# A change to a kernel

A Trainium2 kernel in raw Bass. Each change is traced through the code before it is run; then its result is given, and at the end why.

## The inputs

From the reference program:

~~~python
D_MODEL = 1024
BATCH = 1
SEQ = 256
DEPTH = 1
N_META = 16
EPS = 1e-6
MLA_HEADS = 8
Q_LORA = 384
KV_LORA = 256
QK_NOPE = 64
QK_ROPE = 32
V_DIM = 64
ROPE_BASE = 10000.0
Q_BLOCK = 128
LRU_WIDTH = D_MODEL
LRU_BLOCKS = 8
LRU_BW = LRU_WIDTH // LRU_BLOCKS
CONV_WIDTH = 4
LRU_C = 8.0
N_EXPERTS = 32
TOP_K = 4
D_FF = D_MODEL
SWIGLU_ALPHA = 1.702
SWIGLU_LIMIT = 7.0
EXPERT_BLOCK = 128
OFF_CQ = 0
OFF_CKV = OFF_CQ + Q_LORA
OFF_KR = OFF_CKV + KV_LORA
OFF_RX = OFF_KR + QK_ROPE
OFF_RG = OFF_RX + LRU_WIDTH
OFF_GATE = OFF_RG + LRU_WIDTH
D_IN = OFF_GATE + 2 * D_MODEL
kernel_name = 'hybrid_mla_rglru_moe_meta'
_drawn_inputs = setup_inputs
def setup_inputs(seed: int = 0) -> dict:
    key = jax.random.key(seed)
    ks = jax.random.split(key, 32)
    f32 = jnp.float32
    def nrm(k, shape, scale):
        return jax.random.normal(k, shape, f32) * scale
    def gain(k, shape):
        return 1.0 + 0.01 * jax.random.normal(k, shape, f32)
    L = DEPTH
    a0 = jax.random.uniform(ks[13], (L, LRU_WIDTH), f32, 0.9, 0.999)
    return {
        'x': nrm(ks[0], (BATCH, SEQ, D_MODEL), 1.0),
        'meta_tokens': nrm(ks[1], (N_META, D_MODEL), 1.0),
        'norm_mix_g': gain(ks[2], (L, D_MODEL)),
        'w_in': nrm(ks[3], (L, D_MODEL, D_IN), D_MODEL ** -0.5),
        'b_gate': nrm(ks[4], (L, 2 * D_MODEL), 0.02),
        'q_norm_g': gain(ks[5], (L, Q_LORA)),
        'w_uq': nrm(ks[6], (L, Q_LORA, MLA_HEADS * (QK_NOPE + QK_ROPE)), Q_LORA ** -0.5),
        'kv_norm_g': gain(ks[7], (L, KV_LORA)),
        'w_ukv': nrm(ks[8], (L, KV_LORA, MLA_HEADS * (QK_NOPE + V_DIM)), KV_LORA ** -0.5),
        'w_ao': nrm(ks[9], (L, MLA_HEADS * V_DIM, D_MODEL), (MLA_HEADS * V_DIM) ** -0.5),
        'conv_w': nrm(ks[10], (L, CONV_WIDTH, LRU_WIDTH), CONV_WIDTH ** -0.5),
        'conv_b': nrm(ks[11], (L, LRU_WIDTH), 0.02),
        'w_rg_a': nrm(ks[12], (L, LRU_BLOCKS, LRU_BW, LRU_BW), LRU_BW ** -0.5),
        'b_rg_a': nrm(ks[14], (L, LRU_WIDTH), 0.02),
        'w_rg_x': nrm(ks[15], (L, LRU_BLOCKS, LRU_BW, LRU_BW), LRU_BW ** -0.5),
        'b_rg_x': nrm(ks[16], (L, LRU_WIDTH), 0.02),
        'rg_lambda': jnp.log(a0) - jnp.log1p(-a0),
        'w_ro': nrm(ks[17], (L, LRU_WIDTH, D_MODEL), LRU_WIDTH ** -0.5),
        'w_out': nrm(ks[18], (L, D_MODEL, D_MODEL), D_MODEL ** -0.5),
        'norm_ffn_g': gain(ks[19], (L, D_MODEL)),
        'w_router': nrm(ks[20], (L, D_MODEL, N_EXPERTS), D_MODEL ** -0.5),
        'b_router': nrm(ks[21], (L, N_EXPERTS), 0.01),
        'w_up': nrm(ks[22], (L, N_EXPERTS, D_MODEL, 2 * D_FF), D_MODEL ** -0.5),
        'b_up': nrm(ks[23], (L, N_EXPERTS, 2 * D_FF), 0.02),
        'w_down': nrm(ks[24], (L, N_EXPERTS, D_FF, D_MODEL), D_FF ** -0.5),
        'b_down': nrm(ks[25], (L, N_EXPERTS, D_MODEL), 0.02),
        'norm_final_g': gain(ks[26], (D_MODEL,)),
    }
def setup_inputs(seed=0):
    import zlib
    import numpy as np
    out = dict(_drawn_inputs(seed))
    spreads = {}
    factors = {'b_gate': 3.245,
     'q_norm_g': 4.503,
     'kv_norm_g': 3.686,
     'b_rg_a': 33.802,
     'b_rg_x': 13.977,
     'b_up': 5.218,
     'b_down': 20.99,
     'norm_final_g': 176.431,
     'conv_b': 3.084,
     'norm_ffn_g': 3.097,
     'b_router': 4.33}
    for name, (base, spread) in spreads.items():
        noise = np.random.default_rng([zlib.crc32(name.encode()), seed]).standard_normal(out[name].shape)
        drawn = base * np.exp(spread * noise) if base else spread * noise
        out[name] = __import__('jax').numpy.asarray(drawn.astype(out[name].dtype))
    for name, factor in factors.items():
        out[name] = (out[name] * factor).astype(out[name].dtype)
    return out
~~~

## The kernel

This version passes the check below. Parts that the changes do not touch are left out, as marked.

~~~python
import math
from contextlib import ExitStack
import numpy as np
import concourse.bass as bass
from concourse import mybir
F32 = mybir.dt.float32
I32 = mybir.dt.int32
ALU = mybir.AluOpType
ACT = mybir.ActivationFunctionType
AX_X = mybir.AxisListType.X
P = 128
D = 1024
N_META = 16
SEQ = 256
T = SEQ + N_META
EPS = 1e-6
HEADS = 8
Q_LORA, KV_LORA = 384, 256
NOPE, ROPE, VD = 64, 32, 64
QD = NOPE + ROPE
ROPE_BASE = 10000.0
CONV = 4
LRU_C = 8.0
E = 32
TOP_K = 4
F = 1024
ALPHA, LIMIT = 1.702, 7.0
OFF_CQ = 0
OFF_CKV = OFF_CQ + Q_LORA
OFF_KR = OFF_CKV + KV_LORA
OFF_RX = OFF_KR + ROPE
OFF_RG = OFF_RX + D
OFF_GATE = OFF_RG + D
KT = D // P
QT = Q_LORA // P
KVT = KV_LORA // P
TT = SEQ // P
SCALE = (NOPE + ROPE) ** -0.5
GELU_C = math.sqrt(2.0 / math.pi)
MASKED = -3.0e38
SLOTS = 16
SLOT = 2048
CAP = 64
BLOCKS = SEQ // CAP
UNROLL = 4
GROUPS = E // UNROLL
PER_EXPERT = 12
NCOL = E * BLOCKS + UNROLL
VEC_ROWS = [("norm_mix_g", 8), ("q_norm_g", 3), ("kv_norm_g", 2), ("b_gate", 16), ("conv_w", 32),
            ("conv_b", 8), ("b_rg_a", 8), ("b_rg_x", 8), ("rg_lambda", 8)]
VEC_AT = {}
# ... lines 52 to 55 left out
NVEC = _n
CA = {}
# ... lines 58 to 61 left out
NCA = _n
CB = {}
# ... lines 64 to 67 left out
NCB = _n
def constants():
# ... lines 70 to 82 left out
    a[NOPE:QD, slice(*CA["cos"])] = np.tile(np.cos(ang).astype(np.float32).T, (2, 1))
    a[NOPE:QD, slice(*CA["sin"])] = np.tile(np.sin(ang).astype(np.float32).T, (2, 1))
# ... lines 85 to 91 left out
def mixer_loads():
    loads = [("in", 0, 256), ("in", 256, 256), ("in", 512, 160), ("in", OFF_RX, 256), ("in", OFF_RG, 256),
             ("uq", 0, 384), ("uq", 384, 384), ("ukv", 0, 1024), ("gates", 0, 2)]
    for p in range(1, 4):
        loads += [("in", OFF_RX + 256 * p, 256), ("in", OFF_RG + 256 * p, 256), ("gates", 2 * p, 2)]
    for p in range(4):
        loads += [("in", OFF_GATE + D + 256 * p, 256), ("ro", 256 * p, 256)]
    for h in range(2):
        loads += [("in", OFF_GATE + 512 * h, 256), ("in", OFF_GATE + 512 * h + 256, 256), ("ao", 512 * h, 512)]
    loads += [("out", 2 * r, 2) for r in range(4)]
    return loads
LOADS = mixer_loads()
M0 = len(LOADS)
def layer(nc, x_in, meta_in, vec_in, ca_in, cb_in, w_in, w_uq, w_ukv, w_ao, w_rg_a, w_rg_x, w_ro, w_out,
          norm_ffn_g, w_router, b_router, w_up, b_up, w_down, b_down, norm_final_g, out):
    with ExitStack() as ctx:
        def sb(name, shape, dt=F32):
            return ctx.enter_context(nc.sbuf_tensor(name, shape, dt))
        def sem(name):
            return ctx.enter_context(nc.semaphore(name))
        ring = sb("ring", [P, SLOTS, SLOT])
        X = sb("X", [P, TT, D])
        ca = sb("ca", [P, NCA])
        vec = sb("vec", [P, NVEC])
        small = sb("small", [P, 160])
        WORK = 16800
        work = sb("work", [P, WORK])
        ps = ctx.enter_context(nc.psum_tensor("ps", [P, 8, 512], F32))
        at = [0]
        def view(n, start=None):
            a = at[0] if start is None else start
            if start is None:
                at[0] += n
            assert a + n <= WORK, (a, n)
            return work[:, a:a + n]
        xnT = view(KT * T).rearrange("p (k t) -> p k t", k=KT)
        qh = view(HEADS * SEQ).rearrange("p (h t) -> p h t", h=HEADS)
# ... lines 129 to 131 left out
        cq = view(QT * SEQ).rearrange("p (k t) -> p k t", k=QT)
# ... lines 133 to 146 left out
        PT = view(2 * 384, cq_at).rearrange("p (b k q) -> p b k q", b=2, k=3)
        S = view(2 * T, ckv_at).rearrange("p (b t) -> p b t", b=2)
        xs = view(3 * D, rg_at).rearrange("p (k d) -> p k d", k=3)
        metab = view(D, rg_at + 3 * D)
# ... lines 151 to 156 left out
        vec_rows = view(P, q_at)[0:NVEC, :]
# ... lines 158 to 194 left out
        ident = ca[:, slice(*CA["ident"])]
        ones = ca[:, slice(*CA["ones"])]
        maskc = ca[:, slice(*CA["mask"])]
        rotm = ca[NOPE:QD, slice(*CA["rot"])]
# ... lines 199 to 204 left out
        def v(name, i):
            c = VEC_AT[name] + i
            return vec[:, c:c + 1]
        sm_n = [0]
        def col(n):
            a = sm_n[0]
            sm_n[0] += n
            assert sm_n[0] <= 160
            return small[:, a:a + n]
        hc2 = col(8)
        hc = col(8)
        nhc = col(8)
        hba = col(8)
        hbx = col(8)
        hbg = col(16)
        sp = col(32)
        ssx = col(3)
        rsx = col(3)
        mx = col(2)
        nmx = col(2)
        sm = col(2)
        rsm = col(2)
        ss2 = col(2)
# ... lines 228 to 235 left out
        const_in, vec_in_s, x_in0, x_in1, meta_in_s, moe_in = (sem(n) for n in
                                                         ("const_in", "vec_in_s", "x_in0", "x_in1", "meta_in_s", "moe_in"))
        slot_loaded = [sem(f"slot_loaded{s}") for s in range(SLOTS)]
        weights_used = sem("weights_used")
        dve_chain, act_chain = sem("dve_chain"), sem("act_chain")
        vecT_done, vec_ready, softplus_in, sp_exp = sem("vecT_done"), sem("vec_ready"), sem("softplus_in"), sem("sp_exp")
        x_sumsq, x_var, x_std, x0_sumsq, x0_var, x0_std, x0s_ready, x1s_ready, ms_ready, ident_in = (sem(n) for n in
            ("x_sumsq", "x_var", "x_std", "x0_sumsq", "x0_var", "x0_std", "x0s_ready", "x1s_ready", "ms_ready", "ident_in"))
        proj_done, proj_read = sem("proj_done"), sem("proj_read")
        lora_sq, lora_sum, lora_var, lora_std, lora_ready = (sem(n) for n in
                                                             ("lora_sq", "lora_sum", "lora_var", "lora_std", "lora_ready"))
        krot_done, qrot_done, rope_ready, rope_read = (sem(n) for n in
                                                       ("krot_done", "qrot_done", "rope_ready", "rope_read"))
        scores_done, rowmax_ready, exp_done, probs_ready = (sem(n) for n in
                                                            ("scores_done", "rowmax_ready", "exp_done", "probs_ready"))
# ... lines 251 to 268 left out
        f_sumsq, f_var, f_std, fin_ready, out_stored = (sem(n) for n in
                                                        ("f_sumsq", "f_var", "f_std", "fin_ready", "out_stored"))
        xn2T_ready2, y_zeroed, bdn_in, gfin_in, out_done, lru_tanh, last_added, last_scat, xs_read, ssx_set, hc_ready, lin_ready = (sem(n) for n in
            ("xn2T_ready2", "y_zeroed", "bdn_in", "gfin_in", "out_done", "lru_tanh", "last_added", "last_scat", "xs_read", "ssx_set", "hc_ready", "lin_ready"))
        block = ctx.enter_context(nc.Block())
        jobs = []
        jobs += [("xT", i) for i in range(KT)]
        jobs += [("cq", i) for i in range(QT)] + [("ckv", i) for i in range(KVT)] + [("kr", 0)]
        jobs += [("rx", 0), ("rx", 1), ("rg", 0), ("rg", 1)]
        jobs += [("q", h) for h in range(HEADS)] + [("k", h) for h in range(HEADS)] + [("v", i) for i in range(3)]
        jobs += [("ra", 0), ("ra", 1), ("ri", 0), ("ri", 1)]
        for p in range(1, 4):
            for kinds in (("rx", "rg"), ("ra", "ri")):
                jobs += [(kind, i) for kind in kinds for i in (2 * p, 2 * p + 1)]
        jobs += [("gr", i) for i in range(8)] + [("ga", i) for i in range(8)]
        JOB = {job: n for n, job in enumerate(jobs)}
        UNITS = [(h, b) for h in range(HEADS) for b in range(TT)]
        NU = len(UNITS)
        step_after = {}
        hosts = [(kind, i) for p in range(1, 4) for kind in ("rx", "rg") for i in (2 * p, 2 * p + 1)]
        hosts = hosts[1:] + [("gr", i) for i in range(KT - 1)]
        for s in range(NU + 2):
            step_after[hosts[s]] = s
        def nk(b):
            return N_META + P * (b + 1)
        def ktiles(b):
            return [(t, min(P, nk(b) - P * t)) for t in range(3) if nk(b) > P * t]
        @block.sync
        def _(spe):
            for k in range(3):
# ... lines 299 to 301 left out
                else:
                    spe.dma_start(metab[0:N_META, :], src).then_inc(meta_in_s, 16)
            kview = w_in[0].rearrange("(k p) n -> p k n", p=P)
            for n, (kind, a, w) in enumerate(LOADS):
# ... lines 306 to 355 left out
        def _(pool):
            pool.wait_ge(attn_ready, NU)
            pool.dma_start(gffn, norm_ffn_g[0:1, :].broadcast_to([P, D])).then_inc(moe_in, 16)
            pool.dma_start(wr, w_router[0].rearrange("(k p) e -> p k e", p=P)).then_inc(moe_in, 16)
            pool.dma_start(brt[0:1, :], b_router[0:1, :]).then_inc(moe_in, 16)
            pool.dma_start(cb, cb_in[:, :]).then_inc(moe_in, 16)
            pool.dma_start(bup[0:E, :], b_up[0]).then_inc(moe_in, 16)
            pool.wait_ge(y_zeroed, 1)
            for c in range(2):
                pool.dma_start(y[CAP * c:CAP * c + E, :], b_down[0, :, 512 * c:512 * c + 512]).then_inc(bdn_in, 16)
            pool.wait_ge(h_ready, TT)
            pool.dma_start(gfin, norm_final_g.rearrange("(a d) -> a d", a=1).broadcast_to([P, D])).then_inc(gfin_in, 16)
        @block.tensor
        def _(pe):
            owed = [0]
            def settle(ins):
                if owed[0]:
                    ins.then_inc(weights_used, owed[0])
                    owed[0] = 0
            def slot_of(n):
                return n % SLOTS
            def wait_load(n):
                s = slot_of(n)
                total = sum(32 if LOADS[m][0] == "gates" else 16 for m in range(s, n + 1, SLOTS))
                pe.wait_ge(slot_loaded[s], total)
            def wslot(n, k):
                return ring[:, slot_of(n), :].rearrange("p (k n) -> p k n", k=k)
            load_at = {}
            for n, (kind, a, w) in enumerate(LOADS):
                load_at[(kind, a)] = n
            def begin(job):
                n = JOB[job]
                if n >= 3:
                    pe.wait_ge(proj_read, n - 2)
                return n % 3
            def in_cols(c):
                for (kind, a), n in load_at.items():
                    if kind == "in" and a <= c < a + LOADS[n][2]:
                        return n, c - a, LOADS[n][2]
            def project(job, c, width, lo, hi, part=0, last=False):
                n, o, w = in_cols(c)
                wait_load(n)
                b = begin(job)
                wv = ring[:, slot_of(n), 0:KT * w].rearrange("p (k n) -> p k n", k=KT)
                for k in range(KT):
                    ins = nc.tensor.matmul(ps[part:part + width, b, 0:hi - lo], wv[:, k, o:o + width],
                                           xnT[:, k, lo:hi], start=(k == 0), stop=(k == KT - 1))
                    if k == 0:
                        settle(ins)
                ins.then_inc(proj_done, 1)
                if last:
                    owed[0] += 1
            pe.wait_ge(vec_in_s, 16)
            pe.wait_ge(ident_in, 16)
            nc.tensor.transpose(ps[:, 7, 0:NVEC], vec_rows, ident[0:NVEC, 0:NVEC]).then_inc(vecT_done, 1)
            for t in range(3):
                pe.wait_ge((x0s_ready, x1s_ready, ms_ready)[t], 1)
                if t == 0:
                    pe.wait_ge(vec_ready, 1)
                for i in range(KT):
                    c = slice(P * i, P * i + P)
                    if t < 2:
                        nc.tensor.transpose(ps[:, i, N_META + P * t:N_META + P * t + P], xs[:, t, c], ident)
                    else:
                        nc.tensor.transpose(ps[:, i, 0:N_META], xs[0:N_META, 2, c], ident[0:N_META, 0:N_META])\
                          .then_inc(proj_done, 1)
            pe.wait_ge(proj_read, KT)
            for i in range(QT):
                project(("cq", i), OFF_CQ + P * i, P, N_META, T, last=(i == 1))
            for i in range(KVT):
                project(("ckv", i), OFF_CKV + P * i, P, 0, T, last=(i == 0))
            project(("kr", 0), OFF_KR, ROPE, 0, T, part=NOPE, last=True)
            project(("rx", 0), OFF_RX, P, 0, T)
# ... lines 429 to 436 left out
            ins.then_inc(lora_sum, 1)
            pe.wait_ge(proj_read, JOB[("kr", 0)] + 1)
            nc.tensor.matmul(ps[NOPE:QD, 6, 0:T], rotm, kh[NOPE:QD, 0, :], start=True, stop=True).then_inc(krot_done, 1)
            project(("rg", 0), OFF_RG, P, N_META, T)
            project(("rg", 1), OFF_RG + P, P, N_META, T, last=True)
            pe.wait_ge(lora_ready, 1)
            for h in range(HEADS):
# ... lines 444 to 447 left out
                for k in range(QT):
                    ins = nc.tensor.matmul(ps[0:QD, b, 0:SEQ], wv[:, k, QD * (h % 4):QD * (h % 4) + QD], cq[:, k, :],
                                           start=(k == 0), stop=(k == QT - 1))
                    if k == 0:
                        settle(ins)
                ins.then_inc(proj_done, 1)
                if h % 4 == 3:
                    owed[0] += 1
# ... lines 456 to 459 left out
            for h in range(HEADS):
                b = begin(("k", h))
                for k in range(KVT):
                    ins = nc.tensor.matmul(ps[0:NOPE, b, 0:T], wv[:, k, P * h:P * h + NOPE], ckv[:, k, :],
                                           start=(k == 0), stop=(k == KVT - 1))
                    if k == 0:
                        settle(ins)
                ins.then_inc(proj_done, 1)
            for t in range(3):
                b = begin(("v", t))
                m = min(P, T - P * t)
                for k in range(KVT):
                    ins = nc.tensor.matmul(ps[0:m, b, :].rearrange("p (h d) -> p h d", h=HEADS),
                                           ckv[:, k, P * t:P * t + m],
                                           wv[:, k, :].rearrange("p (h d) -> p h d", h=HEADS)[:, :, NOPE:P],
                                           start=(k == 0), stop=(k == KVT - 1))
                ins.then_inc(proj_done, 1)
            owed[0] += 1
            pe.wait_ge(proj_read, JOB[("q", HEADS - 1)] + 1)
            pe.wait_ge(rope_ready, 1)
            pe.wait_ge(lora_var, 2)
            for g in range(4):
                nc.tensor.matmul(ps[NOPE:QD, 4 + g, :].rearrange("p (h t) -> p h t", h=2), rotm,
                                 qh[NOPE:QD, 2 * g:2 * g + 2, :], start=True, stop=True).then_inc(qrot_done, 1)
            def attention_step(s):
                if s < NU:
                    h, b = UNITS[s]
                    if s == 0:
                        pe.wait_ge(rope_ready, 5)
                        pe.wait_ge(proj_read, JOB[("v", 2)] + 1)
                    if s >= 2:
                        pe.wait_ge(scores_read, s - 1)
                    nc.tensor.matmul(ps[:, 4 + s % 2, 0:nk(b)], qh[0:QD, h, P * b:P * b + P], kh[0:QD, h, 0:nk(b)],
                                     start=True, stop=True).then_inc(scores_done, 1)
                if s >= 2:
                    r = s - 2
                    h, b = UNITS[r]
                    pe.wait_ge(probsT_ready, r + 1)
                    if r >= 1:
                        pe.wait_ge(attn_ready, r)
                    o = VD * (h % 2)
                    kts = ktiles(b)
                    for t, m in kts:
                        ins = nc.tensor.matmul(ps[o:o + VD, 6, 3 * P:4 * P], vtok[0:m, t, VD * h:VD * h + VD],
                                               PT[0:m, r % 2, t, :], start=(t == 0), stop=(t == kts[-1][0]))
                    ins.then_inc(attn_done, 1)
                if 1 <= s <= NU:
                    r = s - 1
                    b = UNITS[r][1]
                    pe.wait_ge(probs_ready, r + 1)
                    for t, m in ktiles(b):
                        ins = nc.tensor.transpose(ps[0:m, 6, P * t:P * t + P], S[:, r % 2, P * t:P * t + m], ident)
                    ins.then_inc(probsT_done, 1)
# ... lines 513 to 537 left out
            def branch_begin():
                d = n_out[0]
                n_out[0] += 1
                if d >= 2:
                    pe.wait_ge(branch_read, d - 1)
                return (3, 7)[d % 2]
# ... lines 544 to 620 left out
            def gather():
                for c in range(2):
                    for i in range(TT):
                        ins = nc.tensor.matmul(ps[CAP * c:CAP * c + CAP, 2, :], pick[:, i, :],
                                               xn2[:, i, 512 * c:512 * c + 512], start=(i == 0), stop=(i == TT - 1))
                ins.then_inc(gather_done, 1)
            def turn_route():
                for i in range(TT):
                    ins = nc.tensor.transpose(ps[:, 5, P * i:P * i + P], gpick[:, i, :], ident)
                ins.then_inc(gpickT_done, 1)
            def turn_gathered():
                for j in range(4):
                    ins = nc.tensor.transpose(ps[:, 3, P * j:P * j + P], xe[:, P * j:P * j + P], ident)
                ins.then_inc(xeT_done, 1)
            def scatter(u, i, it):
                pe.wait_ge(scat_added, (it * UNROLL + u) * TT + (i + 1))
                for c in range(2):
                    ins = nc.tensor.matmul(ps[:, 6 + c, :], gpickT[CAP * c:CAP * c + CAP, (u + 1) % 2, i, :],
                                           y[CAP * c:CAP * c + CAP, :], start=True, stop=True)
                ins.then_inc(scat_done, 1)
# ... lines 641 to 656 left out
                    def loaded(m):
                        s = (M0 + m) % SLOTS
                        before = sum(32 if LOADS[q][0] == "gates" else 16 for q in range(s, M0, SLOTS))
                        pe.wait_ge(slot_loaded[s], it * (16 * UNROLL * PER_EXPERT // SLOTS) + (before + 16 * (m // SLOTS + 1)))
                        return s
# ... lines 662 to 721 left out
        def _(act):
            chain = [0]
            def link(ins):
                chain[0] += 1
                ins.then_inc(act_chain, 1)
                act.wait_ge(act_chain, chain[0])
            act.dma_start(vec_rows, vec_in[:, :]).then_inc(vec_in_s, 16)
            act.dma_start(ca[:, 0:P], ca_in[:, 0:P]).then_inc(ident_in, 16)
            act.dma_start(ca[:, P:], ca_in[:, P:]).then_inc(const_in, 16)
            act.wait_ge(x_in0, 16)
            nc.scalar.activation(xs[:, 0, :], X[:, 0, :], ACT.Square, accum_out=ssx[:, 0:1]).then_inc(x0_sumsq, 1)
            act.wait_ge(x0_var, 1)
            nc.scalar.activation(rsx[:, 0:1], ssx[:, 0:1], ACT.Sqrt).then_inc(x0_std, 1)
            act.wait_ge(meta_in_s, 16)
            act.wait_ge(ssx_set, 1)
            nc.scalar.activation(xs[0:N_META, 2, :], metab[0:N_META, :], ACT.Square,
                                 accum_out=ssx[0:N_META, 2:3]).then_inc(x_sumsq, 1)
            act.wait_ge(x_var, 1)
            nc.scalar.activation(rsx[:, 1:3], ssx[:, 1:3], ACT.Sqrt).then_inc(x_std, 1)
            act.wait_ge(softplus_in, 1)
            nc.scalar.activation(sp[:, 0:8], sp[:, 0:8], ACT.Exp, scale=-1.0).then_inc(sp_exp, 1)
            act.wait_ge(vec_ready, 1)
            def read(job):
                n = JOB[job]
                kind, i = job
                b = i if kind == "xT" else n % 3
                act.wait_ge(proj_done, n + 1)
                if kind == "xT":
                    ins = nc.scalar.activation(xnT[:, i, :], ps[:, b, 0:T], ACT.Copy, scale=v("norm_mix_g", i))
                elif kind == "cq":
                    ins = nc.scalar.activation(cq[:, i, :], ps[:, b, 0:SEQ], ACT.Copy)
                elif kind == "ckv":
                    ins = nc.scalar.activation(ckv[:, i, :], ps[:, b, 0:T], ACT.Copy)
                elif kind == "kr":
                    ins = nc.scalar.activation(kh[NOPE:QD, 0, :], ps[NOPE:QD, b, 0:T], ACT.Copy)
                elif kind == "rx":
                    if i == 0:
                        act.wait_ge(xs_read, 1)
                    if i >= 2:
                        act.wait_ge(conv_ready, i - 1)
                    ins = nc.scalar.activation(rxp[:, i % 2, CONV - 1:], ps[:, b, 0:T], ACT.Copy)
                elif kind == "q":
                    ins = nc.scalar.activation(qh[0:QD, i, :], ps[0:QD, b, 0:SEQ], ACT.Copy)
                elif kind == "k":
                    ins = nc.scalar.activation(kh[0:NOPE, i, :], ps[0:NOPE, b, 0:T], ACT.Copy)
                elif kind == "v":
                    m = min(P, T - P * i)
                    ins = nc.scalar.activation(vtok[0:m, i, :], ps[0:m, b, :], ACT.Copy)
                elif kind == "rg":
                    if i >= 2:
                        act.wait_ge(gelu_free, i // 2)
                    nc.scalar.activation(ug[:, i % 2, :], ps[:, b, 0:SEQ], ACT.Square)
                    ins = nc.scalar.activation(xg[:, i % 2, :], ps[:, b, 0:SEQ], ACT.Copy)
                elif kind == "ra":
                    if i >= 2:
                        act.wait_ge(y_ready_s, i // 2)
                    ins = nc.scalar.activation(tr[:, i % 2, :], ps[:, b, 0:T], ACT.Tanh, bias=hba[:, i:i + 1], scale=0.5)
                elif kind == "ri":
                    ins = nc.scalar.activation(ti[:, i % 2, :], ps[:, b, 0:T], ACT.Tanh, bias=hbx[:, i:i + 1], scale=0.5)
                elif kind == "gr":
                    if i == 0:
                        act.wait_ge(gelu_free, 4)
                    if i >= 4:
                        act.wait_ge(branch_read, i - 3)
                    ins = nc.scalar.activation(ta[:, i % 4, :], ps[:, b, 0:SEQ], ACT.Tanh, bias=hbg[:, 8 + i:9 + i], scale=0.5)
                else:
                    act.wait_ge(branch_read, 4 + i + 1)
                    ins = nc.scalar.activation(ta[:, i % 4, :], ps[:, b, 0:SEQ], ACT.Tanh, bias=hbg[:, i:i + 1], scale=0.5)
                ins.then_inc(proj_read, 1)
            def attention_read(s):
                if 1 <= s <= NU:
# ... lines 793 to 808 left out
            def attention_exp(s):
                if s >= NU:
                    return
                b = UNITS[s][1]
                act.wait_ge(rowmax_ready, s + 1)
                nc.scalar.activation(S[:, s % 2, 0:nk(b)], S[:, s % 2, 0:nk(b)], ACT.Exp, bias=nmx[:, s % 2:s % 2 + 1],
                                     accum_out=sm[:, s % 2:s % 2 + 1]).then_inc(exp_done, 1)
            def gelu(p):
                act.wait_ge(gelu_arg, p + 1)
                nc.scalar.activation(ug, ug, ACT.Tanh, scale=GELU_C).then_inc(gelu_tanh, 1)
# ... lines 819 to 863 left out
            nc.scalar.activation(gpickT[:, 0, :, :], ps[:, 5, 0:SEQ].rearrange("p (i t) -> p i t", i=TT),
                                 ACT.Copy).then_inc(gpickT_ready, 1)
            def experts(it):
                for u in range(UNROLL):
                    n = it * UNROLL + u
                    act.wait_ge(glu_ready, n + 1)
                    nc.scalar.activation(sg, hg, ACT.Sigmoid, scale=ALPHA).then_inc(sig_done, 1)
                    act.wait_ge(gather_done, n + 2)
                    act.wait_ge(xeT_done, n + 1)
                    nc.scalar.activation(xe, ps[:, 2, :], ACT.Copy).then_inc(xe_ready, 1)
                    act.wait_ge(gpickT_done, n + 2)
                    nc.scalar.activation(gpickT[:, (u + 1) % 2, :, :], ps[:, 5, 0:SEQ].rearrange("p (i t) -> p i t", i=TT),
                                         ACT.Copy).then_inc(gpickT_ready, 1)
                    act.wait_ge(actT_done, n + 1)
                    nc.scalar.activation(actT, ps[:, 4, :].rearrange("p (j t) -> p j t", j=4), ACT.Copy)\
                      .then_inc(actT_ready, 1)
                    act.wait_ge(weights_used, n * PER_EXPERT + (M0 + PER_EXPERT))
                    nc.scalar.activation(y, ps[:, 5, :], ACT.Copy).then_inc(y_ready, 1)
            with act.Fori(0, GROUPS) as it:
                experts(it)
# ... lines 884 to 890 left out
            for i in range(TT):
                act.wait_ge(last_added, i + 1)
                nc.scalar.activation(sqf[:, i, :], X[:, i, :], ACT.Square, accum_out=ssf[:, i:i + 1]).then_inc(f_sumsq, 1)
                act.wait_ge(f_var, i + 1)
                nc.scalar.activation(rsf[:, i:i + 1], ssf[:, i:i + 1], ACT.Sqrt).then_inc(f_std, 1)
        @block.vector
        def _(dve):
            chain = [0]
            def link(ins):
                chain[0] += 1
                ins.then_inc(dve_chain, 1)
                dve.wait_ge(dve_chain, chain[0])
            V = nc.vector
            V.memset(ssx[:, 2:3], 1.0).then_inc(ssx_set, 1)
            dve.wait_ge(x_in1, 16)
            V.tensor_tensor_reduce(xs[:, 1, :], X[:, 1, :], X[:, 1, :], 1.0, 0.0, ALU.mult, ALU.add, ssx[:, 1:2])\
             .then_inc(x_sumsq, 1)
            dve.wait_ge(x0_sumsq, 1)
            V.tensor_scalar(ssx[:, 0:1], ssx[:, 0:1], 1.0 / D, EPS, ALU.mult, ALU.add).then_inc(x0_var, 1)
            dve.wait_ge(x_sumsq, 2)
            V.tensor_scalar(ssx[:, 1:3], ssx[:, 1:3], 1.0 / D, EPS, ALU.mult, ALU.add).then_inc(x_var, 1)
            dve.wait_ge(x0_std, 1)
            link(V.reciprocal(rsx[:, 0:1], rsx[:, 0:1]))
            V.tensor_scalar(xs[:, 0, :], X[:, 0, :], rsx[:, 0:1], None, ALU.mult).then_inc(x0s_ready, 1)
            dve.wait_ge(x_std, 1)
            link(V.reciprocal(rsx[:, 1:3], rsx[:, 1:3]))
            V.tensor_scalar(xs[:, 1, :], X[:, 1, :], rsx[:, 1:2], None, ALU.mult).then_inc(x1s_ready, 1)
            V.tensor_scalar(xs[0:N_META, 2, :], metab[0:N_META, :], rsx[0:N_META, 2:3], None, ALU.mult).then_inc(ms_ready, 1)
            dve.wait_ge(vecT_done, 1)
            link(V.tensor_copy(vec[:, :], ps[:, 7, 0:NVEC]))
            lam = vec[:, VEC_AT["rg_lambda"]:VEC_AT["rg_lambda"] + 8]
            link(V.tensor_scalar(sp[:, 8:16], lam, -1.0, None, ALU.mult))
            V.tensor_tensor(sp[:, 0:8], sp[:, 8:16], lam, ALU.max).then_inc(softplus_in, 1)
            V.tensor_scalar(hba, vec[:, VEC_AT["b_rg_a"]:VEC_AT["b_rg_a"] + 8], 0.5, None, ALU.mult)
            V.tensor_scalar(hbx, vec[:, VEC_AT["b_rg_x"]:VEC_AT["b_rg_x"] + 8], 0.5, None, ALU.mult)
            V.tensor_scalar(hbg, vec[:, VEC_AT["b_gate"]:VEC_AT["b_gate"] + 16], 0.5, None, ALU.mult).then_inc(vec_ready, 1)
            dve.wait_ge(sp_exp, 1)
            link(V.tensor_scalar(sp[:, 16:24], sp[:, 0:8], 2.0, None, ALU.add))
            link(V.reciprocal(sp[:, 16:24], sp[:, 16:24]))
            link(V.tensor_tensor(sp[:, 16:24], sp[:, 0:8], sp[:, 16:24], ALU.mult))
            link(V.tensor_tensor(sp[:, 0:8], sp[:, 16:24], sp[:, 16:24], ALU.mult))
            link(V.tensor_scalar(sp[:, 24:32], sp[:, 0:8], 1.0 / 17, 1.0 / 15, ALU.mult, ALU.add))
            for d in (13, 11, 9, 7, 5, 3, 1):
# ... lines 934 to 936 left out
            link(V.tensor_scalar(sp[:, 8:16], sp[:, 8:16], 0.0, None, ALU.max))
            link(V.scalar_tensor_tensor(out=sp[:, 24:32], in0=sp[:, 24:32], scalar=2.0, in1=sp[:, 8:16],
                                        op0=ALU.mult, op1=ALU.add))
            V.tensor_scalar(hc, sp[:, 24:32], -LRU_C / 2, None, ALU.mult)
            V.tensor_scalar(hc2, sp[:, 24:32], -LRU_C, None, ALU.mult)
            V.tensor_scalar(nhc, sp[:, 24:32], LRU_C / 2, None, ALU.mult).then_inc(hc_ready, 1)
            dve.wait_ge(proj_done, KT)
            V.memset(rxp[:, :, 0:CONV - 1], 0.0).then_inc(xs_read, 1)
            dve.wait_ge(proj_read, JOB[("cq", QT - 1)] + 1)
            V.tensor_tensor(sqq, cq, cq, ALU.mult).then_inc(lora_sq, 1)
            dve.wait_ge(proj_read, JOB[("ckv", KVT - 1)] + 1)
            V.tensor_tensor(sqk, ckv, ckv, ALU.mult).then_inc(lora_sq, 1)
            def conv(i):
                k = i % 2
                dve.wait_ge(proj_read, JOB[("rx", i)] + 1)
                if k == 0 and i >= 2:
                    dve.wait_ge(proj_done, JOB[("ri", i - 1)] + 1)
                link(V.tensor_scalar(xc[:, k, :], rxp[:, k, 3:3 + T], v("conv_w", 8 * 3 + i), v("conv_b", i),
                                     ALU.mult, ALU.add))
                for w in (2, 1, 0):
                    ins = V.scalar_tensor_tensor(out=xc[:, k, :], in0=rxp[:, k, w:w + T], scalar=v("conv_w", 8 * w + i),
                                                 in1=xc[:, k, :], op0=ALU.mult, op1=ALU.add)
                    if w:
                        link(ins)
                ins.then_inc(conv_ready, 1)
            dve.wait_ge(xs_read, 1)
            dve.wait_ge(lora_sum, 2)
            V.tensor_scalar(rq, ps[:, 4, 0:SEQ], 1.0 / Q_LORA, EPS, ALU.mult, ALU.add).then_inc(lora_var, 1)
            V.tensor_scalar(rk, ps[:, 5, 0:T], 1.0 / KV_LORA, EPS, ALU.mult, ALU.add).then_inc(lora_var, 1)
            dve.wait_ge(lora_std, 2)
            link(V.reciprocal(rq, rq))
# ... lines 968 to 985 left out
            def gelu_arg_of(p):
                dve.wait_ge(proj_read, JOB[("rg", 2 * p + 1)] + 1)
                link(V.tensor_scalar(ug, ug, 0.044715, 1.0, ALU.mult, ALU.add))
                V.tensor_tensor(ug, ug, xg, ALU.mult).then_inc(gelu_arg, 1)
# ... lines 990 to 1003 left out
            def gelu_end(p):
                dve.wait_ge(gelu_tanh, p + 1)
                V.scalar_tensor_tensor(out=gel[:, 2 * p:2 * p + 2, :], in0=ug, scalar=1.0, in1=xg,
                                       op0=ALU.add, op1=ALU.mult).then_inc(gelu_free, 1)
            def recur_arg(p):
                dve.wait_ge(proj_read, JOB[("ri", 2 * p + 1)] + 1)
                V.scalar_tensor_tensor(out=ti, in0=ti, scalar=1.0, in1=xc, op0=ALU.add, op1=ALU.mult)
                dve.wait_ge(lru_tanh, p + 1)
                V.scalar_tensor_tensor(out=th, in0=tr, scalar=1.0, in1=th, op0=ALU.add, op1=ALU.mult).then_inc(lru_arg, 1)
            def recur(p):
                dve.wait_ge(lru_sqrt, p + 1)
                dve.wait_ge(gelu_free, p + 1)
                link(V.tensor_tensor(ti, ti, th, ALU.mult))
                V.tensor_tensor_scan(tr[:, 0, :], av[:, 0, :], ti[:, 0, :], 0.0, ALU.mult, ALU.add)
                link(V.tensor_tensor_scan(tr[:, 1, :], av[:, 1, :], ti[:, 1, :], 0.0, ALU.mult, ALU.add))
                g2 = gel[:, 2 * p:2 * p + 2, :]
                V.scalar_tensor_tensor(out=g2, in0=g2, scalar=0.5, in1=tr[:, :, N_META:T], op0=ALU.mult, op1=ALU.mult)\
                 .then_inc(y_ready_s, 1)
            def softmax_in(s):
# ... lines 1023 to 1032 left out
                link(V.tensor_reduce(mx[:, k:k + 1], S[:, k, 0:w], AX_X, ALU.max))
                V.tensor_scalar(nmx[:, k:k + 1], mx[:, k:k + 1], -1.0, None, ALU.mult).then_inc(rowmax_ready, 1)
            def softmax_out(s):
                b = UNITS[s][1]
                k = s % 2
                dve.wait_ge(exp_done, s + 1)
                link(V.reciprocal(rsm[:, k:k + 1], sm[:, k:k + 1]))
                V.tensor_scalar(S[:, k, 0:nk(b)], S[:, k, 0:nk(b)], rsm[:, k:k + 1], None, ALU.mult).then_inc(probs_ready, 1)
            def attention_step(s):
                if s < NU:
                    softmax_in(s)
                if s < NU:
                    softmax_out(s)
            def merge_rec(i):
                dve.wait_ge(proj_read, JOB[("gr", i)] + 1)
                dve.wait_ge(branch_done, i + 1)
                V.scalar_tensor_tensor(out=mT[:, i, :], in0=ta[:, i % 4, :], scalar=1.0, in1=ps[:, (3, 7)[i % 2], 0:SEQ],
                                       op0=ALU.add, op1=ALU.mult).then_inc(branch_read, 1)
            def merge_attn(i):
                dve.wait_ge(proj_read, JOB[("ga", i)] + 1)
                dve.wait_ge(branch_done, KT + i + 1)
                link(V.scalar_tensor_tensor(out=ta[:, i % 4, :], in0=ta[:, i % 4, :], scalar=1.0,
                                            in1=ps[:, (3, 7)[i % 2], 0:SEQ], op0=ALU.add, op1=ALU.mult))
                V.tensor_tensor(mT[:, i, :], mT[:, i, :], ta[:, i % 4, :], ALU.add).then_inc(branch_read, 1)
            gelu_end(0)
            for job in jobs[JOB[("ra", 0)]:JOB[("ga", 0)]]:
                kind, i = job
                if kind == "rx":
                    conv(i)
                if kind == "rg" and i % 2 == 1:
                    gelu_arg_of(i // 2)
                if job in step_after:
                    attention_step(step_after[job])
                if kind == "rg" and i % 2 == 1:
                    gelu_end(i // 2)
                if kind == "ri" and i % 2 == 1:
                    recur_arg(i // 2)
                    recur(i // 2)
                if kind == "gr" and i % 2 == 1:
                    merge_rec(i - 1)
                    merge_rec(i)
            for i in range(KT):
                merge_attn(i)
            def pick_tokens(n):
                for i in range(TT):
                    ins = V.tensor_scalar(pick[:, i, :], slot_id[:, 0:CAP], posm[:, i, bass.ds(n, 1)], None, ALU.is_equal)
                ins.then_inc(pick_ready, 1)
            def route(n, par):
                for i in range(TT):
                    V.tensor_scalar(gpick[:, i, :], slot_id, posm[:, i, bass.ds(n, 1)], gate[:, i, bass.ds(n, 1)],
                                    ALU.is_equal, ALU.mult)
                V.tensor_scalar(sel[0:E, par, :], ones[0:E, 0:CAP], pick_e[0:E, bass.ds(n, 1)], None, ALU.mult)\
                 .then_inc(route_ready, 1)
# ... lines 1086 to 1197 left out
_INS = ["x", "meta_tokens", "vec", "ca", "cb", "w_in", "w_uq", "w_ukv", "w_ao", "w_rg_a", "w_rg_x", "w_ro", "w_out",
        "norm_ffn_g", "w_router", "b_router", "w_up", "b_up", "w_down", "b_down", "norm_final_g"]
def kernel(**inputs):
# ... lines 1201 to 1207 left out
    for name in _INS:
        a = arrays[name]
        feed[f"in_{name}_dram"] = a
        args.append(nc.dram_tensor(f"in_{name}_dram", a.shape, mybir.dt.from_np(a.dtype), kind="ExternalInput").ap())
    args.append(nc.dram_tensor("out_0_dram", (1, SEQ, D), F32, kind="ExternalOutput").ap())
# ... lines 1213 to 1216 left out
~~~

## The check

Each version is built for the chip and then run in the instruction-level simulator with its race detector on. The run must end, and the outputs must be finite and agree with the reference within bounds. A version can fail by a data race, a semaphore race, a deadlock, NaN or inf, wrong values, a read of memory that it has not written, or a refusal by the build. The simulator fills memory that was never written with NaN and refuses most reads of bytes that still belong to an earlier tile.

## Change 1, to the kernel above

~~~diff
--- before.py
+++ after.py
@@ -218,6 +218,7 @@
         hbx = col(8)
         hbg = col(16)
         sp = col(32)
+        dummy = col(1)
         ssx = col(3)
         rsx = col(3)
         mx = col(2)
@@ -241,6 +242,7 @@
         vecT_done, vec_ready, softplus_in, sp_exp = sem("vecT_done"), sem("vec_ready"), sem("softplus_in"), sem("sp_exp")
         x_sumsq, x_var, x_std, x0_sumsq, x0_var, x0_std, x0s_ready, x1s_ready, ms_ready, ident_in = (sem(n) for n in
             ("x_sumsq", "x_var", "x_std", "x0_sumsq", "x0_var", "x0_std", "x0s_ready", "x1s_ready", "ms_ready", "ident_in"))
+        ms_rs, xT_done, xT_read, xT_read_dve = sem("ms_rs"), sem("xT_done"), sem("xT_read"), sem("xT_read_dve")
         proj_done, proj_read = sem("proj_done"), sem("proj_read")
         lora_sq, lora_sum, lora_var, lora_std, lora_ready = (sem(n) for n in
                                                              ("lora_sq", "lora_sum", "lora_var", "lora_std", "lora_ready"))
@@ -272,7 +274,6 @@
             ("xn2T_ready2", "y_zeroed", "bdn_in", "gfin_in", "out_done", "lru_tanh", "last_added", "last_scat", "xs_read", "ssx_set", "hc_ready", "lin_ready"))
         block = ctx.enter_context(nc.Block())
         jobs = []
-        jobs += [("xT", i) for i in range(KT)]
         jobs += [("cq", i) for i in range(QT)] + [("ckv", i) for i in range(KVT)] + [("kr", 0)]
         jobs += [("rx", 0), ("rx", 1), ("rg", 0), ("rg", 1)]
         jobs += [("q", h) for h in range(HEADS)] + [("k", h) for h in range(HEADS)] + [("v", i) for i in range(3)]
@@ -285,8 +286,9 @@
         UNITS = [(h, b) for h in range(HEADS) for b in range(TT)]
         NU = len(UNITS)
         step_after = {}
-        hosts = [(kind, i) for p in range(1, 4) for kind in ("rx", "rg") for i in (2 * p, 2 * p + 1)]
-        hosts = hosts[1:] + [("gr", i) for i in range(KT - 1)]
+        hosts = [host for p in range(1, 4)
+                 for host in (("rx", 2 * p), ("rx", 2 * p + 1), ("rg", 2 * p), ("ri", 2 * p + 1))]
+        hosts = hosts[2:] + [("gr", i) for i in range(KT)]
         for s in range(NU + 2):
             step_after[hosts[s]] = s
         def nk(b):
@@ -407,19 +409,19 @@
                     owed[0] += 1
             pe.wait_ge(vec_in_s, 16)
             pe.wait_ge(ident_in, 16)
-            nc.tensor.transpose(ps[:, 7, 0:NVEC], vec_rows, ident[0:NVEC, 0:NVEC]).then_inc(vecT_done, 1)
-            for t in range(3):
+            nc.tensor.transpose(ps[:, 7, 384:384 + NVEC], vec_rows, ident[0:NVEC, 0:NVEC]).then_inc(vecT_done, 1)
+            for t in (0, 2, 1):
                 pe.wait_ge((x0s_ready, x1s_ready, ms_ready)[t], 1)
-                if t == 0:
-                    pe.wait_ge(vec_ready, 1)
                 for i in range(KT):
                     c = slice(P * i, P * i + P)
                     if t < 2:
-                        nc.tensor.transpose(ps[:, i, N_META + P * t:N_META + P * t + P], xs[:, t, c], ident)
+                        ins = nc.tensor.transpose(ps[:, i, N_META + P * t:N_META + P * t + P], xs[:, t, c], ident)
                     else:
-                        nc.tensor.transpose(ps[:, i, 0:N_META], xs[0:N_META, 2, c], ident[0:N_META, 0:N_META])\
-                          .then_inc(proj_done, 1)
-            pe.wait_ge(proj_read, KT)
+                        nc.tensor.transpose(ps[:, i, 0:N_META], xs[0:N_META, 2, c], ident[0:N_META, 0:N_META])
+                    if t == 1:
+                        ins.then_inc(xT_done, 1)
+            pe.wait_ge(xT_read, KT // 2)
+            pe.wait_ge(xT_read_dve, KT // 2)
             for i in range(QT):
                 project(("cq", i), OFF_CQ + P * i, P, N_META, T, last=(i == 1))
             for i in range(KVT):
@@ -465,6 +467,15 @@
                     if k == 0:
                         settle(ins)
                 ins.then_inc(proj_done, 1)
+                if 2 <= h < 6:
+                    g = h - 2
+                    if g == 0:
+                        pe.wait_ge(proj_read, JOB[("q", HEADS - 1)] + 1)
+                        pe.wait_ge(rope_ready, 1)
+                        pe.wait_ge(lora_var, 2)
+                        pe.wait_ge(vec_ready, 1)
+                    nc.tensor.matmul(ps[NOPE:QD, 4 + g, :].rearrange("p (h t) -> p h t", h=2), rotm,
+                                     qh[NOPE:QD, 2 * g:2 * g + 2, :], start=True, stop=True).then_inc(qrot_done, 1)
             for t in range(3):
                 b = begin(("v", t))
                 m = min(P, T - P * t)
@@ -475,12 +486,6 @@
                                            start=(k == 0), stop=(k == KVT - 1))
                 ins.then_inc(proj_done, 1)
             owed[0] += 1
-            pe.wait_ge(proj_read, JOB[("q", HEADS - 1)] + 1)
-            pe.wait_ge(rope_ready, 1)
-            pe.wait_ge(lora_var, 2)
-            for g in range(4):
-                nc.tensor.matmul(ps[NOPE:QD, 4 + g, :].rearrange("p (h t) -> p h t", h=2), rotm,
-                                 qh[NOPE:QD, 2 * g:2 * g + 2, :], start=True, stop=True).then_inc(qrot_done, 1)
             def attention_step(s):
                 if s < NU:
                     h, b = UNITS[s]
@@ -728,27 +733,32 @@
             act.dma_start(vec_rows, vec_in[:, :]).then_inc(vec_in_s, 16)
             act.dma_start(ca[:, 0:P], ca_in[:, 0:P]).then_inc(ident_in, 16)
             act.dma_start(ca[:, P:], ca_in[:, P:]).then_inc(const_in, 16)
+            act.wait_ge(ssx_set, 1)
+            nc.scalar.activation(dummy, dummy, ACT.Sqrt)
             act.wait_ge(x_in0, 16)
             nc.scalar.activation(xs[:, 0, :], X[:, 0, :], ACT.Square, accum_out=ssx[:, 0:1]).then_inc(x0_sumsq, 1)
+            act.wait_ge(meta_in_s, 16)
+            nc.scalar.activation(xs[0:N_META, 2, :], metab[0:N_META, :], ACT.Square,
+                                 accum_out=ssx[0:N_META, 2:3]).then_inc(x_sumsq, 1)
             act.wait_ge(x0_var, 1)
             nc.scalar.activation(rsx[:, 0:1], ssx[:, 0:1], ACT.Sqrt).then_inc(x0_std, 1)
-            act.wait_ge(meta_in_s, 16)
-            act.wait_ge(ssx_set, 1)
-            nc.scalar.activation(xs[0:N_META, 2, :], metab[0:N_META, :], ACT.Square,
-                                 accum_out=ssx[0:N_META, 2:3]).then_inc(x_sumsq, 1)
             act.wait_ge(x_var, 1)
             nc.scalar.activation(rsx[:, 1:3], ssx[:, 1:3], ACT.Sqrt).then_inc(x_std, 1)
+            act.wait_ge(ms_rs, 1)
+            nc.scalar.activation(xs[0:N_META, 2, :], metab[0:N_META, :], ACT.Copy, scale=rsx[0:N_META, 2:3])\
+              .then_inc(ms_ready, 1)
+            act.wait_ge(vec_ready, 1)
+            for i in range(0, KT, 2):
+                act.wait_ge(xT_done, i + 1)
+                nc.scalar.activation(xnT[:, i, :], ps[:, i, 0:T], ACT.Copy, scale=v("norm_mix_g", i)).then_inc(xT_read, 1)
             act.wait_ge(softplus_in, 1)
             nc.scalar.activation(sp[:, 0:8], sp[:, 0:8], ACT.Exp, scale=-1.0).then_inc(sp_exp, 1)
-            act.wait_ge(vec_ready, 1)
             def read(job):
                 n = JOB[job]
                 kind, i = job
-                b = i if kind == "xT" else n % 3
+                b = n % 3
                 act.wait_ge(proj_done, n + 1)
-                if kind == "xT":
-                    ins = nc.scalar.activation(xnT[:, i, :], ps[:, b, 0:T], ACT.Copy, scale=v("norm_mix_g", i))
-                elif kind == "cq":
+                if kind == "cq":
                     ins = nc.scalar.activation(cq[:, i, :], ps[:, b, 0:SEQ], ACT.Copy)
                 elif kind == "ckv":
                     ins = nc.scalar.activation(ckv[:, i, :], ps[:, b, 0:T], ACT.Copy)
@@ -901,6 +911,7 @@
                 ins.then_inc(dve_chain, 1)
                 dve.wait_ge(dve_chain, chain[0])
             V = nc.vector
+            V.memset(dummy, 1.0)
             V.memset(ssx[:, 2:3], 1.0).then_inc(ssx_set, 1)
             dve.wait_ge(x_in1, 16)
             V.tensor_tensor_reduce(xs[:, 1, :], X[:, 1, :], X[:, 1, :], 1.0, 0.0, ALU.mult, ALU.add, ssx[:, 1:2])\
@@ -913,17 +924,20 @@
             link(V.reciprocal(rsx[:, 0:1], rsx[:, 0:1]))
             V.tensor_scalar(xs[:, 0, :], X[:, 0, :], rsx[:, 0:1], None, ALU.mult).then_inc(x0s_ready, 1)
             dve.wait_ge(x_std, 1)
-            link(V.reciprocal(rsx[:, 1:3], rsx[:, 1:3]))
+            V.reciprocal(rsx[:, 1:3], rsx[:, 1:3]).then_inc(ms_rs, 1)
+            dve.wait_ge(ms_rs, 1)
             V.tensor_scalar(xs[:, 1, :], X[:, 1, :], rsx[:, 1:2], None, ALU.mult).then_inc(x1s_ready, 1)
-            V.tensor_scalar(xs[0:N_META, 2, :], metab[0:N_META, :], rsx[0:N_META, 2:3], None, ALU.mult).then_inc(ms_ready, 1)
             dve.wait_ge(vecT_done, 1)
-            link(V.tensor_copy(vec[:, :], ps[:, 7, 0:NVEC]))
+            link(V.tensor_copy(vec[:, :], ps[:, 7, 384:384 + NVEC]))
             lam = vec[:, VEC_AT["rg_lambda"]:VEC_AT["rg_lambda"] + 8]
-            link(V.tensor_scalar(sp[:, 8:16], lam, -1.0, None, ALU.mult))
-            V.tensor_tensor(sp[:, 0:8], sp[:, 8:16], lam, ALU.max).then_inc(softplus_in, 1)
             V.tensor_scalar(hba, vec[:, VEC_AT["b_rg_a"]:VEC_AT["b_rg_a"] + 8], 0.5, None, ALU.mult)
             V.tensor_scalar(hbx, vec[:, VEC_AT["b_rg_x"]:VEC_AT["b_rg_x"] + 8], 0.5, None, ALU.mult)
             V.tensor_scalar(hbg, vec[:, VEC_AT["b_gate"]:VEC_AT["b_gate"] + 16], 0.5, None, ALU.mult).then_inc(vec_ready, 1)
+            for i in range(1, KT, 2):
+                dve.wait_ge(xT_done, i + 1)
+                V.tensor_scalar(xnT[:, i, :], ps[:, i, 0:T], v("norm_mix_g", i), None, ALU.mult).then_inc(xT_read_dve, 1)
+            link(V.tensor_scalar(sp[:, 8:16], lam, -1.0, None, ALU.mult))
+            V.tensor_tensor(sp[:, 0:8], sp[:, 8:16], lam, ALU.max).then_inc(softplus_in, 1)
             dve.wait_ge(sp_exp, 1)
             link(V.tensor_scalar(sp[:, 16:24], sp[:, 0:8], 2.0, None, ALU.add))
             link(V.reciprocal(sp[:, 16:24], sp[:, 16:24]))
@@ -940,7 +954,7 @@
             V.tensor_scalar(hc, sp[:, 24:32], -LRU_C / 2, None, ALU.mult)
             V.tensor_scalar(hc2, sp[:, 24:32], -LRU_C, None, ALU.mult)
             V.tensor_scalar(nhc, sp[:, 24:32], LRU_C / 2, None, ALU.mult).then_inc(hc_ready, 1)
-            dve.wait_ge(proj_done, KT)
+            dve.wait_ge(xT_done, KT)
             V.memset(rxp[:, :, 0:CONV - 1], 0.0).then_inc(xs_read, 1)
             dve.wait_ge(proj_read, JOB[("cq", QT - 1)] + 1)
             V.tensor_tensor(sqq, cq, cq, ALU.mult).then_inc(lora_sq, 1)
@@ -1057,17 +1071,19 @@
             gelu_end(0)
             for job in jobs[JOB[("ra", 0)]:JOB[("ga", 0)]]:
                 kind, i = job
+                if job in step_after:
+                    attention_step(step_after[job])
                 if kind == "rx":
+                    if i % 2 == 0:
+                        recur(i // 2 - 1)
                     conv(i)
                 if kind == "rg" and i % 2 == 1:
                     gelu_arg_of(i // 2)
-                if job in step_after:
-                    attention_step(step_after[job])
-                if kind == "rg" and i % 2 == 1:
                     gelu_end(i // 2)
                 if kind == "ri" and i % 2 == 1:
                     recur_arg(i // 2)
-                    recur(i // 2)
+                if job == ("gr", 0):
+                    recur(3)
                 if kind == "gr" and i % 2 == 1:
                     merge_rec(i - 1)
                     merge_rec(i)
~~~

### Trace

1. Hunks in order.
 - `dummy = col(1)` in `small`.
 - Semaphores `ms_rs`, `xT_done`, `xT_read`, `xT_read_dve`.
 - The xT jobs leave `jobs`, so every JOB index falls by 8.
 - `hosts` is rebuilt.
 - PE: the vector transpose goes to bank 7, columns 384 on. Token order is 0, 2, 1, without the `vec_ready` wait. There are new waits before `cq`.
 - PE: the q rotations (banks 4..7) move into the k loop, after h = 2..5.
 - ACT: a dummy Sqrt, meta square earlier, meta scaling, and even xT reads.
 - DVE: a dummy memset, odd xT reads, softplus later, and the `rxp` guard on `xT_done`.
 - DVE main loop: attention first, `recur` deferred.

2. Space in `small`. The printed columns are 40 + 16 + 32 + 1 + 3 + 3 + 10 = 105 of 160. The remainder is in lines left out, and growth is one column.

3. Dummy. DVE writes `dummy`, then memsets `ssx[:, 2:3]` with `ssx_set`. ACT waits `ssx_set` 1 before the Sqrt. The Trainium skill gives VectorE a strict FIFO queue, and hba/hbx/`vec_ready` use the same form of cover. The value 1.0 is finite, and nobody else reads it.

4. Can the statistics handshake hang?
 - ACT: square x0 (`x0_sumsq`), meta square (`x_sumsq`), wait `x0_var`, Sqrt, wait `x_var`, Sqrt of 1:3, wait `ms_rs`.
 - DVE: reduce x1 (`x_sumsq`), wait `x0_sumsq`, `x0_var`, wait `x_sumsq` 2, `x_var`, wait `x0_std`, wait `x_std`, reciprocal (`ms_rs`).
 - Each wait is met by an earlier item of the other list. The memset of `ssx[:, 2:3]` precedes the accumulator write through `ssx_set`.
 - The DVE reciprocal is followed by `dve.wait_ge(ms_rs, 1)`, which replaces the link before `xs[:, 1, :]` is scaled.

5. Meta tokens. ACT squares into `xs[0:16, 2, :]`, then overwrites it with metab times `rsx[0:N_META, 2:3]` after `ms_rs`. A [P,1] scale on Copy is a legal operand. PE t=2 waits `ms_ready`. The buffers that alias metab are reused only after this read: DVE's writes from the `rxp` memset on follow its wait for `xT_done` 8, PE's t=1 work follows t=2, and t=2 waited for `ms_ready`.

6. xT counting. PE increments `xT_done` only at t=1, for i = 0..7. At value i+1, bank i holds columns 16:144 (t=0), 0:16 (t=2) and 144:272 (t=1), which makes 0:272 complete. ACT takes i = 0,2,4,6 and DVE 1,3,5,7, each with its own counter. PE waits 4 and 4 before `cq`, so banks 0..7 are read and xnT is whole. ACT waits `vec_ready` for the gain; DVE wrote `vec` itself behind a link.

7. Bank 7. NVEC = 8+3+2+16+32+8+8+8+8 = 93, so the vector occupies 384:477 of 512. Tokens occupy 0:272, so bytes are disjoint. Is DVE's copy of 384:477 ordered against token transposes into bank 7? It waits only `vecT_done` 1, while PE's t=0 needs just `x0s_ready`. Nothing orders them by semaphore. The Trainium skill warns that PE write and VectorE read on one bank and quadrant collide on silicon even at disjoint columns.
 
 How this check treats such a pair must come from the check's own behaviour. In `attention_step`, PE writes attention output to bank 6, 384:512, signals `attn_done`, and then transposes into bank 6, 0:384 after only `probs_ready`. That value was granted by the previous step's softmax and cannot depend on the output's reader. So the base, which passes, contains an unordered pair of this shape. Data is not mixed, as fp32 transposes here never accumulate. This is a remaining risk, not a shown failure.

8. Does bank 7's reader order against later writers? The g=3 rotation writes bank 7; `pe.wait_ge(vec_ready, 1)` covers the copy, and `xT_read_dve` 4 covers i=7. Banks 4 and 5 are covered by `lora_var` 2, bank 6 by `rope_ready` 1.

9. Rotation in the k loop. After k2, PE waits for `proj_read` of q7. ACT reads q jobs in order with no k-dependence, so this is met. qh is complete before g=0. k projections use banks 0..2. DVE's rope lines are partly left out; the printed earlier work of DVE needs only jobs before k. PE now issues the rotations earlier, which relaxes their consumers. `rope_ready` 5 still precedes scores.

10. Indices after removing xT. `cq0` is n=0, bank 0; job n>=3 waits `proj_read` n-2, so the bank's previous reader is done. Printed absolute counts come from JOB; `dve.wait_ge(proj_done, KT)` became `xT_done`. The printed reader uses n % 3, matching `begin`.

11. Hosts. The list has 12 - 2 + 8 = 18 = NU+2 entries: rg2, ri3, rx4, rx5, rg4, ri5, rx6, rx7, rg6, ri7, gr0..gr7. Steps 0..15 carry softmax work, the last on gr5. Steps 16 and 17 do nothing on DVE.

12. Deferred `recur`. recur(0) runs at rx2, recur(1) at rx4, recur(2) at rx6, recur(3) at gr0.
 - ACT's ra2 waits `y_ready_s` 1, given at rx2; ra4 waits 2, given at rx4; ra6 waits 3, given at rx6. All precede those reads.
 - ACT's rx4 read needs `conv_ready` 3, from conv(2), done. At rx5 DVE runs attention before conv(5), and ACT's rx5 read needs only `conv_ready` 4, from conv(4). No cycle.
 - ti, tr and th are not refilled before `y_ready_s`, since ri follows ra on ACT.
 - gelu_end(p) precedes recur(p), so `gelu_free` p+1 is met.

13. New hosts ri3, ri5, ri7: DVE finishes `attention_step` before `recur_arg`. If ACT waited for `lru_arg` before `attention_exp`, each would wait for the other. ACT's loop is left out. Similarly at gr0 the attention step now precedes recur(3); a PE branch matmul issued before the scores would wait for `y_ready_s` 4. PE's loop is left out too. Neither hang is shown by printed lines.

14. Softplus now comes after DVE's xT reads; ACT waits `softplus_in` after its even reads. No loop arises: DVE's odd reads need only PE, and PE needs only the loads, `x0s_ready`, `ms_ready` and `x1s_ready`, all issued before.

15. Weighing. No certain fault follows. The riskiest new access is DVE's bank 7 copy beside the token transposes, kept apart in bytes by column 384. Next are the hidden ACT and PE orders at ri and gr0. The forecast is a pass, with a bank conflict or a deadlock as the alternatives.

Verdict before the run: it passes the check (chance of passing: 73 in 100).

### Result

The version failed with a data race.

~~~text
PsumBankConflict: PSUM bank conflict (core 0): DVE READ(ps) and the earlier PE WRITE(ps) both use PSUM bank 7, partitions 0-31, and nothing orders them: the earlier instruction is PE instruction #9 and engine DVE is only synchronized with PE instructions through #1.
Prior Instruction I-973 :  PE Matmult out=[dt.float32@ps_set+3600:[[4096, 128], [1, 128]]] in=[dt.float32@ca_set:[[1104, 128], [1, 128]], dt.float32@work_set+11168:[[16800, 128], [1, 128]]] start_tensor_calc=True stop_tensor_calc=True is_transpose=True tile_size=(128, 128) tile_position=(0, 0) 
Current Instruction I-3399 : DVE TensorCopy wait:S[vecT_done]>=1 out=[dt.float32@vec_set:[[93, 128], [1, 93]]] in=[dt.float32@ps_set+3968:[[4096, 128], [1, 93]]]  update:S[dve_chain]++1
~~~

## Trying a fix

Step 7 found this pair: PE #9, at `ps` offset 3600, is the t=0, i=7 token transpose, and DVE's `TensorCopy` reads offset 3968, both in bank 7. PE must wait for that copy before this write; waiting only at bank 7 leaves i=0..6 early.

~~~diff
--- before.py
+++ after.py
@@ -415,4 +415,6 @@
                 for i in range(KT):
                     c = slice(P * i, P * i + P)
+                    if t == 0 and i == KT - 1:
+                        pe.wait_ge(vec_ready, 1)
                     if t < 2:
                         ins = nc.tensor.transpose(ps[:, i, N_META + P * t:N_META + P * t + P], xs[:, t, c], ident)
~~~

DVE raises `vec_ready` after the linked copy, so every token write to bank 7 follows that read. DVE reaches `vec_ready` needing only `vecT_done` and the ACT statistics, none of which needs a token transpose, so the wait closes no cycle. No count or space changes. The main risk is what the first fault hid: the left-out ACT and PE loops at the new hosts ri3, ri5, ri7 and gr0 may deadlock. A pass is more likely. Chance of passing: 80 in 100.

The patched version passed the check.

The run confirms that `vec_ready` before the i=7 write orders bank 7, and that the deadlock feared at ri3, ri5, ri7 and gr0, a guess at left-out loops, does not occur. The patched version was not run on a chip. On the way to `vec_ready` DVE also waits for `x_in1`, a load that the try did not name. The patch cures the fault, but the last `t == 0` transpose and the `t == 2` ones now follow DVE's x1 scaling, and they and the `t == 1` ones follow the bias scalings, although only the copy has to come first. Moving the copy before the x1 scaling and letting PE wait for an increment on the copy would ask for less.

## Why change 1 failed

The rule goes by bank and partitions, so separate columns do not help. Before the change `if t == 0: pe.wait_ge(vec_ready, 1)` held every token transpose behind the copy; the change deleted it.

The Trainium skill's PSUM page says a TensorE write and a VectorE read of one bank and quadrant at once raise `PSUM_COLLISION`, even at disjoint columns, and readers mostly get wrong data. A chip is therefore exposed. The reported pair may be apart in time, but the copy directly follows the `x1s_ready` instruction, near the `t == 2` and `t == 1` transposes into bank 7 (likely overlap, not run).

The trace in hindsight. Step 7 went wrong. It found the exact pair ("Nothing orders them by semaphore") and the skill's warning, then dismissed both. It claimed that the base "contains an unordered pair of this shape" in bank 6. That assumed who reads the attention output and when, although that reader is not among the printed lines, so the precedent was never established. Disjoint bytes cannot close a bank rule. Step 15 rests on this: its "No certain fault follows" is false, since step 7 had already found the unordered pair.

Step 12 has a slip: `conv_ready` 4 comes from conv(3), not conv(4). Its conclusion stands, as rx5's read needs nothing from conv(5) or conv(4). The hangs left open in step 13 concern `hosts` and `recur` orders that the patched version keeps, and it ran to the end.

To carry over. When a wait between two engines' accesses to PSUM is removed because the columns no longer overlap, check order per bank and 32-partition quadrant; disjoint columns in one bank and quadrant still need an order between the engines, directly or through other waits.
